# First FFN's norm moved later: token square sums, norm matmul bank, ScalarE and VectorE issue order, and the lower-bound setup

A Trainium2 kernel in raw Bass, reviewed for correctness before it was run.

## The reference

~~~python
import jax, jax.numpy as jnp
from jax import lax
import numpy as np
D_MODEL = 1024
BATCH = 1
SEQ = 512
DEPTH = 2
DEC_BATCH = 8
DEC_SEQ = 4
PAST_LEN = 4096
PAGE_SIZE = 128
N_MIXERS = 2
N_GLA = (DEPTH + 1) // 2
N_HGRN = DEPTH // 2
CHUNK = 64
GLA_HEADS = 4
GLA_KEY_DIM = D_MODEL // 2
GLA_VAL_DIM = D_MODEL
GLA_DK = GLA_KEY_DIM // GLA_HEADS
GLA_DV = GLA_VAL_DIM // GLA_HEADS
GLA_GATE_RANK = 16
GLA_GATE_NORM = 16.0
HGRN_EXPAND = 128
HGRN_HEADS = D_MODEL // HGRN_EXPAND
HGRN_F_DIM = D_MODEL
HGRN_I_DIM = D_MODEL
HGRN_DF = HGRN_F_DIM // HGRN_HEADS
HGRN_DI = HGRN_I_DIM // HGRN_HEADS
D_FF = 2816
PLE_DIM = 256
RMS_EPS = 1e-6
kernel_name = 'hybrid_gla_hgrn2_macaron_step'
def rms_norm(x, w):
    xf = x.astype(jnp.float32)
    y = xf * lax.rsqrt(jnp.mean(xf * xf, axis=-1, keepdims=True) + RMS_EPS)
    return (y * w.astype(jnp.float32)).astype(x.dtype)
def swiglu(h, w_gu, w_down):
    gate, up = jnp.split(h @ w_gu, 2, axis=-1)
    return (jax.nn.silu(gate) * up) @ w_down
def chunked_gated_linear_recurrence(q, k, v, g, s0, scale):
    B, T, H, K = q.shape
    V = v.shape[-1]
    c = min(CHUNK, T)
    n = -(-T // c)
    pad = n * c - T
    f32 = jnp.float32
    q, k, v, g = (a.astype(f32) for a in (q, k, v, g))
    if pad:
        pw = ((0, 0), (0, pad), (0, 0), (0, 0))
        q, k, v, g = (jnp.pad(a, pw) for a in (q, k, v, g))
    to_chunks = lambda a: jnp.moveaxis(a.reshape(B, n, c, H, a.shape[-1]), 1, 0)
    mask = jnp.tril(jnp.ones((c, c), dtype=bool))[None, :, :, None, None]
    def step(S, inp):
        qc, kc, vc, gc = inp
        b = jnp.cumsum(gc, axis=1)
        rel = b[:, :, None] - b[:, None, :]
        decay = jnp.exp(jnp.where(mask, rel, -jnp.inf))
        attn = jnp.einsum('bthk,bshk,btshk->bhts', qc, kc, decay) * scale
        o_intra = jnp.einsum('bhts,bshv->bthv', attn, vc)
        o_inter = jnp.einsum('bthk,bhkv->bthv', qc * jnp.exp(b), S) * scale
        b_last = b[:, -1]
        k_dec = kc * jnp.exp(b_last[:, None] - b)
        S_new = S * jnp.exp(b_last)[..., None] + jnp.einsum('bshk,bshv->bhkv', k_dec, vc)
        return S_new, o_intra + o_inter
    S, o = lax.scan(step, s0.astype(f32), (to_chunks(q), to_chunks(k), to_chunks(v), to_chunks(g)))
    o = jnp.moveaxis(o, 0, 1).reshape(B, n * c, H, V)[:, :T]
    return o, S.astype(s0.dtype)
def gla_mixer(u, w_in, w_gk_up, b_gk, gn, w_out, s0):
    B, T, _ = u.shape
    z = u @ w_in
    cuts = np.cumsum([GLA_KEY_DIM, GLA_KEY_DIM, GLA_VAL_DIM, GLA_VAL_DIM]).tolist()
    q, k, v, g, r = jnp.split(z, cuts, axis=-1)
    gk = jax.nn.log_sigmoid((r @ w_gk_up + b_gk).astype(jnp.float32)) / GLA_GATE_NORM
    heads = lambda a, d: a.reshape(B, T, GLA_HEADS, d)
    o, s = chunked_gated_linear_recurrence(heads(q, GLA_DK), heads(k, GLA_DK), heads(v, GLA_DV),
                                           heads(gk, GLA_DK), s0, GLA_DK ** -0.5)
    o = rms_norm(o.astype(u.dtype), gn) * jax.nn.silu(heads(g, GLA_DV))
    return o.reshape(B, T, GLA_VAL_DIM) @ w_out, s
def hgrn2_mixer(u, w_in, gn, w_out, lb, s0):
    B, T, _ = u.shape
    z = u @ w_in
    cuts = [HGRN_F_DIM, 2 * HGRN_F_DIM, 2 * HGRN_F_DIM + HGRN_I_DIM]
    q, f, i, g = jnp.split(z, cuts, axis=-1)
    q = jax.nn.silu(q)
    f = f.astype(jnp.float32)
    log_f = jnp.logaddexp(jnp.log(lb), jnp.log1p(-lb) + jax.nn.log_sigmoid(f))
    k = (1.0 - lb) * jax.nn.sigmoid(-f)
    heads = lambda a, d: a.reshape(B, T, HGRN_HEADS, d)
    o, s = chunked_gated_linear_recurrence(heads(q, HGRN_DF), heads(k, HGRN_DF), heads(i, HGRN_DI),
                                           heads(log_f, HGRN_DF), s0, 1.0)
    o = rms_norm(o.astype(u.dtype), gn) * jax.nn.silu(heads(g, HGRN_DI))
    return o.reshape(B, T, HGRN_I_DIM) @ w_out, s
def trunk(x, p, st_gla, st_hgrn, ffn1_norm, ffn1_w_gu, ffn1_w_down, mix_norm,
          gla_w_in, gla_w_gk_up, gla_b_gk, gla_gn, gla_w_out,
          hgrn_w_in, hgrn_gn, hgrn_w_out, hgrn_lower_bounds,
          ffn2_norm, ffn2_w_gu, ffn2_w_down, ple_norm, ple_w_gate, ple_w_proj, final_norm):
    lbs = jax.nn.softmax(hgrn_lower_bounds.astype(jnp.float32), axis=0)
    lbs = jnp.cumsum(lbs, axis=0) - lbs[0]
    new_gla, new_hgrn = [], []
    h = x
    for li in range(DEPTH):
        h = h + 0.5 * swiglu(rms_norm(h, ffn1_norm[li]), ffn1_w_gu[li], ffn1_w_down[li])
        u = rms_norm(h, mix_norm[li])
        j = li // N_MIXERS
        if li % N_MIXERS == 0:
            m, s = gla_mixer(u, gla_w_in[j], gla_w_gk_up[j], gla_b_gk[j], gla_gn[j], gla_w_out[j], st_gla[j])
            new_gla.append(s)
        else:
            m, s = hgrn2_mixer(u, hgrn_w_in[j], hgrn_gn[j], hgrn_w_out[j], lbs[li], st_hgrn[j])
            new_hgrn.append(s)
        h = h + m
        h = h + 0.5 * swiglu(rms_norm(h, ffn2_norm[li]), ffn2_w_gu[li], ffn2_w_down[li])
        gate = jax.nn.sigmoid(rms_norm(h, ple_norm[li]) @ ple_w_gate[li])
        h = h + gate * (p[li] @ ple_w_proj[li])
    return rms_norm(h, final_norm), jnp.stack(new_gla), jnp.stack(new_hgrn)
def setup_inputs(seed: int = 0) -> dict:
    key = jax.random.key(seed)
    ks = iter(jax.random.split(key, 40))
    nrm = lambda shape, scale: jax.random.normal(next(ks), shape, jnp.float32) * scale
    gain = lambda shape: 1.0 + nrm(shape, 0.02)
    D = D_MODEL
    gla_in_w = 2 * GLA_KEY_DIM + 2 * GLA_VAL_DIM + GLA_GATE_RANK
    hgrn_in_w = 2 * HGRN_F_DIM + 2 * HGRN_I_DIM
    return {
        'x_prompt': nrm((BATCH, SEQ, D), 1.0),
        'x_sample': nrm((DEC_BATCH, DEC_SEQ, D), 1.0),
        'state_gla': nrm((N_GLA, DEC_BATCH, GLA_HEADS, GLA_DK, GLA_DV), 0.5),
        'state_hgrn': nrm((N_HGRN, DEC_BATCH, HGRN_HEADS, HGRN_DF, HGRN_DI), 0.5),
        'p_prompt': nrm((DEPTH, BATCH, SEQ, PLE_DIM), 1.0),
        'p_sample': nrm((DEPTH, DEC_BATCH, DEC_SEQ, PLE_DIM), 1.0),
        'ffn1_norm': gain((DEPTH, D)),
        'ffn1_w_gu': nrm((DEPTH, D, 2 * D_FF), D ** -0.5),
        'ffn1_w_down': nrm((DEPTH, D_FF, D), D_FF ** -0.5),
        'mix_norm': gain((DEPTH, D)),
        'gla_w_in': nrm((N_GLA, D, gla_in_w), D ** -0.5),
        'gla_w_gk_up': nrm((N_GLA, GLA_GATE_RANK, GLA_KEY_DIM), GLA_GATE_RANK ** -0.5),
        'gla_b_gk': nrm((N_GLA, GLA_KEY_DIM), 0.1),
        'gla_gn': gain((N_GLA, GLA_DV)),
        'gla_w_out': nrm((N_GLA, GLA_VAL_DIM, D), GLA_VAL_DIM ** -0.5),
        'hgrn_w_in': nrm((N_HGRN, D, hgrn_in_w), D ** -0.5),
        'hgrn_gn': gain((N_HGRN, HGRN_DI)),
        'hgrn_w_out': nrm((N_HGRN, HGRN_I_DIM, D), HGRN_I_DIM ** -0.5),
        'hgrn_lower_bounds': nrm((DEPTH, HGRN_F_DIM), 0.1),
        'ffn2_norm': gain((DEPTH, D)),
        'ffn2_w_gu': nrm((DEPTH, D, 2 * D_FF), D ** -0.5),
        'ffn2_w_down': nrm((DEPTH, D_FF, D), D_FF ** -0.5),
        'ple_norm': gain((DEPTH, D)),
        'ple_w_gate': nrm((DEPTH, D, D), D ** -0.5),
        'ple_w_proj': nrm((DEPTH, PLE_DIM, D), PLE_DIM ** -0.5),
        'final_norm': gain((D,)),
    }
def reference(x_prompt, x_sample, state_gla, state_hgrn, p_prompt, p_sample,
              ffn1_norm, ffn1_w_gu, ffn1_w_down, mix_norm,
              gla_w_in, gla_w_gk_up, gla_b_gk, gla_gn, gla_w_out,
              hgrn_w_in, hgrn_gn, hgrn_w_out, hgrn_lower_bounds,
              ffn2_norm, ffn2_w_gu, ffn2_w_down, ple_norm, ple_w_gate, ple_w_proj, final_norm):
    weights = (ffn1_norm, ffn1_w_gu, ffn1_w_down, mix_norm,
               gla_w_in, gla_w_gk_up, gla_b_gk, gla_gn, gla_w_out,
               hgrn_w_in, hgrn_gn, hgrn_w_out, hgrn_lower_bounds,
               ffn2_norm, ffn2_w_gu, ffn2_w_down, ple_norm, ple_w_gate, ple_w_proj, final_norm)
    bp = x_prompt.shape[0]
    zero_gla = jnp.zeros((N_GLA, bp, GLA_HEADS, GLA_DK, GLA_DV), jnp.float32)
    zero_hgrn = jnp.zeros((N_HGRN, bp, HGRN_HEADS, HGRN_DF, HGRN_DI), jnp.float32)
    y_prompt, gla_prompt, hgrn_prompt = trunk(x_prompt, p_prompt, zero_gla, zero_hgrn, *weights)
    y_sample, gla_sample, hgrn_sample = trunk(x_sample, p_sample, state_gla, state_hgrn, *weights)
    return (y_prompt, y_sample, gla_prompt, gla_sample, hgrn_prompt, hgrn_sample)
_drawn_inputs = setup_inputs
def setup_inputs(seed=0):
    import zlib
    import numpy as np
    out = dict(_drawn_inputs(seed))
    spreads = {}
    factors = {'ffn1_norm': 3.729,
     'gla_gn': 15.034,
     'hgrn_gn': 57.296,
     'ffn2_norm': 6.566,
     'ple_norm': 64.0,
     'final_norm': 7.773}
    for name, (base, spread) in spreads.items():
        noise = np.random.default_rng([zlib.crc32(name.encode()), seed]).standard_normal(out[name].shape)
        drawn = base * np.exp(spread * noise) if base else spread * noise
        out[name] = __import__('jax').numpy.asarray(drawn.astype(out[name].dtype))
    for name, factor in factors.items():
        out[name] = (out[name] * factor).astype(out[name].dtype)
    return out
~~~

## The kernel before

This version passed the check below.

Parts that the change does not touch are left out, as marked.

~~~python
from contextlib import ExitStack
import concourse.bass as bass
from concourse import mybir
ALU = mybir.AluOpType
ACT = mybir.ActivationFunctionType
F32 = mybir.dt.float32
F32R = mybir.dt.float32r
U32 = mybir.dt.uint32
P = 128
D = 1024
KT_D = D // P
T_PROMPT = 512
N_SEQ, T_SEQ = 8, 4
T_SAMPLE = N_SEQ * T_SEQ
T = T_PROMPT + T_SAMPLE
HALF = T // 2
F_FF = 2816
NF = F_FF // P
PLE = 256
EPS = 1e-6
RING = 4
UNIT = 1024
ROW_GN = 9 * KT_D
ROW_BGK = ROW_GN + 3
ROW_LB = ROW_BGK + 4
VROWS = ROW_LB + 2 * KT_D
N_VEC_LOADS = 9
N_LN = 12
DOWN_KT = [(0, 8), (8, 16), (16, 22)]
PLAIN = 2
NK = NF - PLAIN
KH = KT_D // 2
UP_UNITS = 2 * PLAIN
XPARTS = 4
DOWN_UNITS = 3 * KT_D
FFN_UNITS = UP_UNITS + DOWN_UNITS
CHUNK = 128
NCH = T_PROMPT // CHUNK
LEVELS = 7
REP = P // T_SAMPLE
LASTTILE = T - P
SROW = P - T_SAMPLE
VCOLS = 512
GLA_UNITS = [13, 12]
HGRN_UNITS = [16, 16]
OUT_UNITS = 8
PLE_GATE_UNITS, PLE_PROJ_UNITS = 8, 2
PLE_ORDER = [0, 1, None, None, 2, 3, 4, 5, 6, 7]
START = {}
# ... lines 50 to 62 left out
N_UNITS = _n
# ... lines 64 to 95 left out
GROUPS = [Group(gi) for gi in range(4)]
N_STATE = [0]
# ... lines 98 to 100 left out
N_HEADS = [0, 2, 4, 8, 12]
N_KD = [0, 1, 2, 4, 6]
SEQ_PARTS = [(0, 1, 2), (3, 4, 5), (6, 7)]
US_BANKS = [0, 6, 7]
V_BANKS = [0, 1, 2, 3, 7]
OUT_BANKS = [2, 4, 2, 4, 2, 0, 4, 6]
# ... lines 107 to 109 left out
def _build(nc, a, o, ctx):
    def sb(name, shape, dt=F32, where=ctx):
        return where.enter_context(nc.sbuf_tensor(name, shape, dt))
    ps = ctx.enter_context(nc.psum_tensor("ps", [P, 8, 512], F32))
    psf = ps[:].rearrange("p b n -> p (b n)")
    H = sb("h_resid", [P, KT_D, T])
    UH = sb("u_high", [P, KT_D, T], F32R)
    UL = sb("u_low", [P, KT_D, T], F32R)
    RAW = sb("w_raw", [P, RING, UNIT])
    WH = sb("w_high", [P, RING, UNIT], F32R)
    WL = sb("w_low", [P, RING, UNIT], F32R)
# ... lines 121 to 125 left out
    SEL = sb("sample_rows", [P, 2, T_SAMPLE])
# ... lines 127 to 134 left out
    DEC = sb("decay_chunk", [P, 4, NCH])
    DECS = sb("decay_seq", [P, 4, N_SEQ])
    with ExitStack() as region:
        HH = sb("hid_high", [P, NF, T], F32R, region)
        HL = sb("hid_low", [P, NF, T], F32R, region)
    with ExitStack() as region:
        sb("al6_free", [P, NF * T - 4 * 512 - 8 * KH * HALF], F32, region)
        SUM = sb("w_sums", [P, 4, 512], F32, region)
        TD = sb("u_diffs", [P, 4, 2, KH * HALF], F32R, region)
        HID = sb("hidden", [P, NF, T], F32, region)
    with ExitStack() as region:
        sb("al7_free", [P, NF * T - 8 * KH * HALF], F32, region)
        TDF = sb("u_diffs_full", [P, 4, 2, KH * HALF], F32, region)
    with ExitStack() as region:
        XIN = sb("x_tok", [P, 5, D], F32, region)
    with ExitStack() as region:
        YF = sb("y_feat", [P, KT_D, T], F32, region)
        YT = sb("y_tok", [P, 5, D], F32, region)
    with ExitStack() as region:
        PIN = sb("p_tok", [P, 5, PLE], F32, region)
        PH = sb("p_high", [P, 2, T], F32R, region)
        PL = sb("p_low", [P, 2, T], F32R, region)
        PT = sb("p_feat", [P, 2, T], F32, region)
        GT = sb("ple_gate", [P, KT_D, T], F32, region)
        PX = sb("ple_proj", [P, KT_D, T], F32, region)
    with ExitStack() as region:
        OHB = sb("o_high_b", [P, 4, T], F32R, region)
    with ExitStack() as region:
        Q = sb("q", [P, 4 * T], F32, region)
        K = sb("k", [P, 4 * T], F32, region)
        G = sb("gate_sum", [P, 4 * T], F32, region)
        V = sb("v_tok", [P, 5, VCOLS], F32, region)
        AT = sb("attn", [P, 16, P], F32, region)
        ATS = sb("attn_s", [P, 4, T_SAMPLE], F32, region)
        OG = sb("out_gate", [P, KT_D, T], F32, region)
        KTb = sb("k_tilde", [P, 2, 8 * P], F32, region)
        QTb = sb("q_tilde", [P, 2, 8 * P], F32, region)
        EX = sb("ex", [P, 4 * T], F32, region)
        EP = sb("ex_chunk", [P, 4 * T], F32, region)
    with ExitStack() as region:
# ... lines 175 to 177 left out
        KD = sb("kdec_tok", [P, 16, P], F32, region)
        S0 = sb("states_s", [P, N_SEQ, VCOLS], F32, region)
        sb("al_pad", [P, 2 * 8 * P + 4 * T - N_SEQ * VCOLS], F32, region)
        ST = sb("states", [P, 4, VCOLS], F32, region)
    with ExitStack() as region:
# ... lines 183 to 185 left out
        OL = sb("o_low", [P, KT_D, T], F32R, region)
    with ExitStack() as region:
        sb("al2_q", [P, 4 * T], F32, region)
        ORS = sb("head_rstd", [P, 4, T], F32, region)
    with ExitStack() as region:
        for nm, w in (("al4_q", 4 * T), ("al4_k", 4 * T), ("al4_g", 4 * T), ("al4_v", 5 * VCOLS)):
            sb(nm, [P, w], F32, region)
        OHA = sb("o_high_a", [P, 4, T], F32R, region)
    with ExitStack() as region:
        for nm, w in (("al5_q", 4 * T), ("al5_k", 4 * T), ("al5_g", 4 * T), ("al5_v", 5 * VCOLS)):
            sb(nm, [P, w], F32, region)
        GX = sb("gate_tmp", [P, 4 * T], F32, region)
    ROWS = rstd[0:VROWS, 0:P]
# ... lines 199 to 216 left out
    s = {n: ctx.enter_context(nc.semaphore(n)) for n in names}
    raw_sem = [s["raw0"], s["raw1"], s["raw2"], s["raw3"]]
    x_sem = [s["x_in0"], s["x_in1"], s["x_in2"], s["x_in3"]]
    def pair(b):
        return ps[:, b:b + 2, 0:HALF]
    def halves(ap):
        return ap.rearrange("p (a b) -> p a b", a=2)
    def tile_of(t3, m):
# ... lines 225 to 233 left out
    RT = OG[:, KT_D - 1, :]
    LLB, L1M = lbd[:, 3, :], lbd[:, 1, :]
    WUP = KTb[:, 1, 0:512]
    KTS = tU[:, 0:P]
    QTS = tU[:, P:2 * P].rearrange("p (i t) -> p i t", i=2)
    SQ = G[:, 2 * T:2 * T + 1024].rearrange("p (i n) -> p i n", i=2)
# ... lines 240 to 242 left out
    KR = tG[:, 0:4 * P].rearrange("p (h j t) -> p h j t", h=4, j=REP)
# ... lines 244 to 272 left out
    DK, EQ = EX[:, 0:2 * T], EX[:, 2 * T:4 * T]
# ... lines 274 to 278 left out
    def pair_slots(base, k):
        n = (base + 2 * k) % RING
        return (n, n + 1) if n < RING - 1 else (0, RING - 1)
    def pair_loads(base, F, k, slot):
        n = base + (slot - base) % RING
        return 16 * (n // RING + 1 + (NK // 2) * F + k // 2 + 1)
    def loads(n):
        return 16 * (n // RING + 1 + (NK // 2) * sum(n >= START["ffn", f] + UP_UNITS for f in range(4)))
    def half_slot(w, base, h, n=1):
        return w[:, (base + h // 2) % RING, (h % 2) * 512:(h % 2) * 512 + n * 512]
    def nth(F, per, k, i):
        return per * (NK * F + k) + i
    def prod_no(F, k, i):
        n = 7 * k + {"P1": 0, "P6": 2, "P2": 3, "P7": 4, "P5": 5, "P4": 6, "P3": 8}[i]
        return 7 * NK * F + min(max(n, 1), 7 * NK)
    block = ctx.enter_context(nc.Block())
    @block.sync
    def _(sp):
        def load_unit(base, i, j, src, nkt, width):
            n = base + j
            slot = n % RING
            if n >= RING:
                sp.wait_ge(s["lo_made"], n - RING + 1)
            sp.dma_start(RAW[:, slot, 0:nkt * width].rearrange("p (k n) -> p k n", k=nkt), src)\
              .then_inc(raw_sem[slot], 16)
        def cols(w, k0, k1, c0, n):
            v = w.rearrange("(k p) n -> p k n", p=P)
            return v[:, k0:k1, bass.ds(c0, n)]
        def ffn(F):
            l, base = F // 2, START["ffn", F]
            gu, dn = w_gu[F % 2][l], w_dn[F % 2][l]
# ... lines 310 to 405 left out
    def _(pe):
# ... lines 407 to 409 left out
        def unit_ready(n):
            pe.wait_ge(s["lo_made"], n + 1)
        def products(slot, nk, k0, kt_total, bank, xh, xl, m0=0, kw=P, before=None, w0=0, cut=HALF, read=None):
            for k in range(nk):
                kk = k0 + k
                if before is not None:
                    before(kk)
                for part, (wk, x) in enumerate((("h", xh), ("h", xl), ("l", xh))):
                    for hf, (t0, t1) in enumerate(((0, cut), (cut, T))):
                        mm = pe.matmul(ps[:, bank + hf, 0:t1 - t0], weights(slot, w0 + k, wk, m0, P, kw),
                                       x[:, kk - w0, t0:t1],
                                       start=(kk == 0 and part == 0), stop=(kk == kt_total - 1 and part == 2))
                if read is not None and k < nk - 1:
                    mm.then_inc(read, 1)
            return mm
        def wait_u(e):
            def before(kk):
                pe.wait_ge(s["u_done"], 8 * e + kk + 1)
            return before
        def norm(e, by_token=False):
            pe.wait_ge(s["ssq_added"], 8 * e + 8)
            pe.wait_ge(s["h_done"], 8 * e + 7)
            sums = ssq if e else tG
            for hf in range(2):
                mm = pe.matmul(ps[:, 4 + hf, 0:HALF], ones[:, :], sums[:, hf * HALF:(hf + 1) * HALF], start=True, stop=True)
            if by_token:
                for c in range(5):
                    t0 = c * P if c < 4 else LASTTILE
                    mm = pe.matmul(ps[:, 4, 300 + c:301 + c], ssq[:, t0:t0 + P], ones[:, 0:1], start=True, stop=True)
            mm.then_inc(s["norm_mm"], 1)
        def ffn(F):
            base, e = START["ffn", F], 2 * F
            down = base + UP_UNITS
            def chunk(f):
                bank = 4 * f
                if f == 0 and e == 0:
                    pe.wait_ge(s["h_done"], 5)
                elif f == 0:
                    pe.wait_ge(s["h_done"], 8 * e + 6)
                else:
                    pe.wait_ge(s["h_done"], 8 * e + 8)
                    pe.wait_ge(s["rstd_done"], e + 1)
                for up in range(2):
                    n = base + 2 * f + up
                    unit_ready(n)
                    products(n % RING, KT_D, 0, KT_D, bank + 2 * up, UH, UL,
                             before=wait_u(e) if f == 0 else None).then_inc(s["mm_units"], 1)
                    if f == 0 and up == 0:
                        norm(e)
            def block_of(x, kh, th):
                return lambda k: x[:, kh * KH + k, th * HALF:(th + 1) * HALF]
            def diff(t):
                return [lambda k, p=p: TD[:, t, p, k * HALF:(k + 1) * HALF] for p in range(2)]
            def product(h, xh, xl, bank, start):
                for k in range(KH):
                    for part, (w, x) in enumerate(((WH, xh), (WH, xl), (WL, xh))):
                        mm = pe.matmul(ps[:, bank, 0:HALF], half_slot(w, base, h)[:, k * P:(k + 1) * P], x(k),
                                       start=start and k == 0 and part == 0, stop=k == KH - 1 and part == 2,
                                       skip_group_check=True)
                mm.then_inc(s["prod_mm"], 1)
            def last_product(k):
                pe.wait_ge(s["sum_lo"], nth(F, 5, k, 5))
                pe.wait_ge(s["prod_out"], nth(F, 4, k, 2))
# ... lines 473 to 475 left out
            for k in range(NK):
                b = 4 * (k % 2)
                if k < PLAIN:
                    pe.wait_ge(s["tg_done"], PLAIN * F + k + 1)
                    pe.wait_ge(s["up_evicted"], PLAIN * F + k + 1)
                else:
                    pe.wait_ge(s["prod_out"], nth(F, 4, k - 2, 4))
# ... lines 483 to 516 left out
        def feature_tile(gr, j, n):
# ... lines 518 to 521 left out
            elif gr.g == 0 and j == 2:
                pe.wait_ge(s["h_done"], 8 * e + 8)
                pe.wait_ge(s["rstd_done"], e + 1)
                pe.wait_ge(s["feat_out"], gr.feat0 + j - 1)
            elif j == gr.nfeat:
# ... lines 527 to 546 left out
            products(n % RING, KT_D, 0, KT_D, b, UH, UL,
                     before=wait_u(e) if j == 0 and gr.g == 0 else None,
                     cut=T_PROMPT // 2 if gr.has_r <= j < gr.nfeat else HALF).then_inc(s["mm_units"], 1)
            if j == 0 and gr.g == 0:
                norm(e, True)
# ... lines 552 to 777 left out
        def ple(l):
            n = START["ple", l]
            e = 4 * l + 3
            for i, m in enumerate(PLE_ORDER):
# ... lines 782 to 801 left out
                if m is None:
                    for j in range(4 * (i - 2), 4 * (i - 2) + 4):
                        if j == 0:
                            pe.wait_ge(s["p_lo"], 2 * l + 2)
                            pe.wait_ge(s["rstd_done"], e + 1)
                        elif j in (2, 3):
                            pe.wait_ge(s["ple_t"], 8 * l + j - 1)
# ... lines 809 to 858 left out
        for c in range(3, 5):
            if c == 3:
                pe.wait_ge(s["ln_done"], N_LN)
            else:
                pe.wait_ge(s["y_out_v"], 1)
# ... lines 864 to 867 left out
    def _(act):
        def high(n):
            slot = n % RING
            act.wait_ge(raw_sem[slot], loads(n))
            F = sum(n >= START["ffn", f] + UP_UNITS for f in range(4)) - 1
# ... lines 873 to 878 left out
        def square_out(e, m):
            act.wait_ge(s["h_done"], 8 * e + m + 1)
            act.wait_ge(s["ssq_added"], 8 * e + m - 1)
            act.activation((tG, tU)[m % 2][:, :], H[:, m, :], ACT.Square).then_inc(s["sq_done"], 1)
        def scaled_out(m):
            act.activation(YF[:, m, :], H[:, m, :], ACT.Copy, scale=gain_of(8, m)).then_inc(s["y_even"], 1)
# ... lines 885 to 889 left out
        def tile_out(e, m, mc):
            act.wait_ge(s["h_done"], m + (8 * e + 1))
            if not isinstance(m, int) or 8 * e + m >= 2:
                act.wait_ge(s["ssq_added"], m + (8 * e - 1))
            if not isinstance(m, int):
                act.wait_ge(s["pool_const"], 1)
            if e < 8:
                act.activation(flat_of(UH, m), flat_of(H, m), ACT.Copy,
                               scale=gain_of(e, m)).then_inc(s["uh_done"], 1)
            act.activation((tG, tU)[mc % 2][:, :], flat_of(H, m), ACT.Square).then_inc(s["sq_done"], 1)
        def gain_of(e, m):
            return gains[:, gain_row(e), m:m + 1] if isinstance(m, int) else \
                gains[:, gain_row(e), bass.ds(m, 1)]
        def norm(e, by_token=False):
            act.preload_act_table_set("natural_log_exp_and_others")
            act.wait_ge(s["norm_mm"], e + 1)
            if by_token:
                act.activation(rstdT[:, :], ps[:, 4, 300:305], ACT.Ln, bias=consts[:, 0:1], scale=1.0 / D).then_inc(s["ln_done"], 1)
            act.activation(halves(rstd[:, :]), pair(4), ACT.Ln, bias=consts[:, 0:1], scale=1.0 / D).then_inc(s["ln_done"], 1)
            done = e + 1 + (e > 0) + (e > 4)
            act.wait_ge(s["ln_done"], done)
            if by_token:
                act.activation(rstdT[:, :], rstdT[:, :], ACT.Exp, scale=-0.5)
            act.activation(rstd[:, :], rstd[:, :], ACT.Exp, scale=-0.5).then_inc(s["rstd_done"], 1)
        def ffn(F):
            base, e = START["ffn", F], 2 * F
            def wait_raw(k, i):
                slot = pair_slots(base, k)[i]
                act.wait_ge(raw_sem[slot], pair_loads(base, F, k, slot))
                return slot
            def wait_free(k, before, plain):
                if k == 0:
                    act.wait_ge(s["mm_units"], base + plain + 1)
                else:
                    act.wait_ge(s["prod_mm"], prod_no(F, k - 1, before))
            def high_rows(k):
                g = wait_raw(k, 0)
                wait_free(k, "P2", 0)
# ... lines 928 to 945 left out
            def part_copy(k, i):
                b = 4 * (k % 2) + i
                act.wait_ge(s["prod_mm"], prod_no(F, k, ("P1", "P6")[i]))
                if k >= 2:
                    act.wait_ge(s["prod_out"], nth(F, 4, k - 2, 4))
                act.activation(ps[:, b + 1, 0:HALF], ps[:, b, 0:HALF], ACT.Copy).then_inc(s["part_copied"], 1)
            def part7(k):
                act.wait_ge(s["prod_mm"], prod_no(F, k, "P7"))
                if k:
                    act.wait_ge(s["prod_out"], nth(F, 4, k - 1, 3))
                act.activation(P7, ps[:, 4 * (k % 2) + 3, 0:HALF], ACT.Copy).then_inc(s["part_copied"], 1)
            def up_out(f):
                if f or F:
                    act.wait_ge(s["hid_mul"], NF * F + f)
                act.wait_ge(s["mm_units"], base + 2 * f + 2)
                act.wait_ge(s["pool_const"], 1)
                act.activation(halves(tU[:, :]), pair(4 * f + 2), ACT.Copy, scale=-1.0).then_inc(s["up_evicted"], 1)
            def silu(f):
                if f < PLAIN:
                    act.wait_ge(s["tg_done"], PLAIN * F + f + 1)
                else:
                    act.wait_ge(s["prod_out"], nth(F, 4, f - PLAIN, 4))
                act.activation(tG[:, :], tG[:, :], ACT.Silu).then_inc(s["silu_done"], 1)
            def hid_high(f):
                act.wait_ge(s["hid_mul"], NF * F + f + 1)
                if f >= 2:
                    act.wait_ge(s["sum_lo"], nth(F, 5, NK - 1, 5))
                if f >= 6:
                    act.wait_ge(s["prod_mm"], prod_no(F, NK - 1, ("P7", "P6", "P5", "P4")[(f - 6) // 4]))
                act.activation(HH[:, f, :], HID[:, f, :], ACT.Copy).then_inc(s["hid_hi"], 1)
            high(base + 2)
            high(base + 3)
            for i in range(KH):
                act.wait_ge(s["h_done"], 8 * e + i + 1)
                act.activation(SUM[:, i, 0:HALF], H[:, i, 0:HALF], ACT.Copy, scale=gain_of(e, i)).then_inc(s["b11_made"], 1)
            norm(e)
            for i, (t, sign) in enumerate(((T1, -1.0), (T2, -1.0), (T3, 1.0), (T4, -1.0))):
                act.wait_ge(s["diff_u"], 16 * F + 4 * i + 4)
                act.activation(TD[:, t, 0, :], TDF[:, t, 1, :], ACT.Copy, scale=sign).then_inc(s["diff_hi"], 1)
            high_rows(0)
            up_out(0)
            silu(0)
            high_sum2(0)
            high_sums(0)
            for k in range(NK):
                high_corner(k)
                if k == 0:
                    up_out(1)
                    silu(1)
                part_copy(k, 0)
                high_sum4(k)
                if k:
                    silu(k + PLAIN - 1)
                part_copy(k, 1)
                if k + 1 < NK:
                    high_rows(k + 1)
# ... lines 1002 to 1071 left out
        def values_out(gr, tiles):
            act.wait_ge(s["mm_units"], gr.v_unit + 4)
            act.wait_ge(s["rstd_done"], gr.norm + 1)
            for c in tiles:
                if c < 4:
# ... lines 1077 to 1103 left out
        def level_keys(gr, l):
            gi, gs = gr.gi, gr.gate_scale
            act.wait_ge(s["diff_made"], (LEVELS - 1) * gi + l)
            dk = DK[:, 0:gr.NH * (2 * P + 16 * (l == 1))]
            act.activation(dk, dk, ACT.Exp, scale=gs).then_inc(s["ek_made"], 1)
        def level_out(gr, l):
            gi, NH = gr.gi, gr.NH
# ... lines 1111 to 1130 left out
        def gate_end(gr):
# ... lines 1132 to 1135 left out
            act.wait_ge(s["gd_made"], k)
            act.activation(ex, ex, ACT.Abs).then_inc(s["gd_abs"], 1)
            act.wait_ge(s["gd_abs"], k)
            act.activation(ex, ex, ACT.Exp, scale=-1.0).then_inc(s["gd_exp"], 1)
            act.wait_ge(s["gd_exp"], k)
            act.activation(ex, ex, ACT.Ln, bias=consts[:, 1:2]).then_inc(s["gd_ln"], 1)
            act.wait_ge(s["kx_made"], k)
            act.activation(kk, kk, ACT.Exp).then_inc(s["k_made"], 1)
        def log_sigmoid_tail(gr, x):
            k = gr.gi + 1
            ex = GX[:, 0:gr.NH * T]
            act.preload_act_table_set("natural_log_exp_and_others")
            act.activation(ex, x, ACT.Abs).then_inc(s["gate_abs"], 1)
            act.wait_ge(s["gate_abs"], k)
            act.activation(ex, ex, ACT.Exp, scale=-1.0).then_inc(s["gate_exp"], 1)
            act.wait_ge(s["gate_exp"], k)
            act.activation(ex, ex, ACT.Ln, bias=consts[:, 1:2]).then_inc(s["gate_ln"], 1)
        def mix(gr):
            gi, NH = gr.gi, gr.NH
# ... lines 1155 to 1157 left out
            act.wait_ge(s["gate_made"], (LEVELS + 1) * (gi + 1))
            act.activation(EP[:, 0:NH * T], G[:, 0:NH * T], ACT.Exp, scale=gs).then_inc(s["chunk_exp"], 1)
            act.wait_ge(s["ksuf_made"], 2 * gi + 2)
            act.activation(EX[:, 0:NH * T], EX[:, 0:NH * T], ACT.Exp, scale=gs).then_inc(s["ksuf_exp"], 1)
            act.activation(DEC[:, 0:NH, :].rearrange("p h (a r) -> p (h a) r", r=2), view(G, P - 1, [(2 * P, 2 * NH), (1, 2)]),
                           ACT.Exp, scale=gs).then_inc(s["dec_made"], 1)
            ends = samples(G, gr).rearrange("p (x l) -> p x l", l=T_SEQ)[:, :, T_SEQ - 1]
            act.activation(DECS[:, 0:NH, :].rearrange("p h b -> p (h b)"), ends, ACT.Exp, scale=gs).then_inc(s["dec_made"], 1)
            level_out(gr, LEVELS - 1)
            for part in range(NH // 2):
# ... lines 1168 to 1195 left out
            act.activation(ORS[:, 0:NH, T_PROMPT:T], ps[:, 1, P:P + NH * T_SAMPLE].rearrange("p (h t) -> p h t", h=NH),
                           ACT.Ln, bias=consts[:, 0:1], scale=1.0 / gr.V).then_inc(s["var_ln"], 1)
            act.wait_ge(s["var_ln"], 2 * gi + 2)
            for h in range(NH):
                act.activation(ORS[:, h, :], ORS[:, h, :], ACT.Exp, scale=-0.5).then_inc(s["ors_made"], 1)
        def out_high(l):
            for j in range(4):
# ... lines 1203 to 1261 left out
        def x_out(m):
            act.wait_ge(s["x_turned"], m + 1)
            act.wait_ge(s["h_done"], m)
            act.activation(H[:, m, :], psf[:, 1024 * (m % 4):1024 * (m % 4) + T], ACT.Copy).then_inc(s["h_done"], 1)
        def square(c):
            rows = P if c < 4 else T_SAMPLE
            x = XIN[0:rows, c, :]
            act.activation(x, x, ACT.Square, accum_out=rstdT[0:rows, c:c + 1]).then_inc(s["sq_done"], 4 if c == 4 else 1)
        def square_sums(c):
            rows = P if c < 4 else T_SAMPLE
            turn = mirror if c % 2 else ident
            act.activation(tG[0:rows, c * P:c * P + rows], turn[0:rows, 0:rows], ACT.Copy, scale=rstdT[0:rows, c:c + 1])\
               .then_inc(s["ssq_added"], 4 if c == 4 else 1)
        for m in range(KT_D):
            if m % 2:
                x_out(m)
            if m == 0:
                act.wait_ge(s["vec_made"], 1)
            act.wait_ge(s["h_done"], m + 1)
            high_out(0, m)
            if m in (1, 6):
                high(m // 6)
        for c in range(5):
            square(c)
        act.wait_ge(s["tail_zero"], 1)
        act.wait_ge(s["sq_done"], 8)
        for c in range(5):
            square_sums(c)
        act.wait_ge(s["lb_a"], 1)
        act.activation(lbd[:, 1, :], lbd[:, 0, :], ACT.Abs).then_inc(s["lb_b"], 1)
        act.wait_ge(s["lb_b"], 1)
        act.activation(lbd[:, 2, :], lbd[:, 1, :], ACT.Exp, scale=-1.0).then_inc(s["lb_b"], 1)
        act.wait_ge(s["lb_b"], 2)
        act.activation(lbd[:, 5, :], lbd[:, 2, :], ACT.Ln, bias=consts[:, 1:2]).then_inc(s["lb_c"], 1)
        for l in range(2):
            ffn(2 * l)
            for g in range(2):
                features(GROUPS[2 * l + g])
                mix(GROUPS[2 * l + g])
            out_proj(l)
            ffn(2 * l + 1)
            ple(l)
        act.preload_act_table_set("natural_log_exp_and_others")
        act.wait_ge(s["norm_mm"], 9)
        act.activation(rstdT[:, 0:4], ps[:, 6, 0:4], ACT.Ln, bias=consts[:, 0:1], scale=1.0 / D).then_inc(s["ln_done"], 1)
        act.activation(rstdT[0:T_SAMPLE, 4:5], ps[0:T_SAMPLE, 6, 4:5], ACT.Ln, bias=consts[0:T_SAMPLE, 0:1], scale=1.0 / D)\
           .then_inc(s["ln_done"], 1)
        act.wait_ge(s["ln_done"], N_LN)
        act.activation(rstdT[:, 0:4], rstdT[:, 0:4], ACT.Exp, scale=-0.5).then_inc(s["rstd_done"], 1)
        act.activation(rstdT[0:T_SAMPLE, 4:5], rstdT[0:T_SAMPLE, 4:5], ACT.Exp, scale=-0.5).then_inc(s["rstd_done"], 1)
        act.wait_ge(s["rstd_done"], 10)
        for c in (1, 3):
            act.wait_ge(s["y_turned"], c + 1)
            act.activation(YT[:, c, :], psf[:, 1024 * c:1024 * c + D], ACT.Copy, scale=rstdT[:, c:c + 1]).then_inc(s["y_out_a"], 1)
    @block.vector
    def _(dve):
# ... lines 1318 to 1333 left out
        def ffn(F):
            base, e = START["ffn", F], 2 * F
            t1, t2 = slice(0, HALF), slice(HALF, T)
            def gate_out(f):
                if f or F:
                    dve.wait_ge(s["hid_mul"], NF * F + f)
                dve.wait_ge(s["mm_units"], base + 2 * f + 2)
                dve.wait_ge(s["rstd_done"], e + 1)
                dve.tensor_tensor(halves(tG[:, :]), pair(4 * f), halves(rstd[:, :]), ALU.mult).then_inc(s["tg_done"], 1)
            def diffs():
                def td(t, i):
                    return TDF[:, t, 1, i * HALF:(i + 1) * HALF]
                for i in range(KH):
                    dve.wait_ge(s["b11_made"], 4 * F + i + 1)
                    dve.scalar_tensor_tensor(out=td(T1, i), in0=H[:, i, t2], scalar=gains[:, gain_row(e), i:i + 1],
                                             in1=SUM[:, i, 0:HALF], op0=ALU.mult, op1=ALU.subtract).then_inc(s["diff_u"], 1)
                for i in range(KH):
                    dve.wait_ge(s["diff_u"], 16 * F + i + 1)
                    dve.scalar_tensor_tensor(out=td(T2, i), in0=H[:, KH + i, t2], scalar=gains[:, gain_row(e), KH + i:KH + i + 1],
                                             in1=td(T1, i), op0=ALU.mult, op1=ALU.subtract).then_inc(s["diff_u"], 1)
                for i in range(KH):
                    dve.wait_ge(s["diff_u"], 16 * F + 4 + i + 1)
                    dve.tensor_tensor(td(T3, i), td(T2, i), SUM[:, i, 0:HALF], ALU.subtract).then_inc(s["diff_u"], 1)
                for i in range(KH):
                    dve.scalar_tensor_tensor(out=td(T4, i), in0=H[:, KH + i, t1], scalar=gains[:, gain_row(e), KH + i:KH + i + 1],
                                             in1=td(T2, i), op0=ALU.mult, op1=ALU.subtract).then_inc(s["diff_u"], 1)
            def diffs_low():
                dve.wait_ge(s["diff_u"], 16 * F + 16)
                for i, (t, sign) in enumerate(((T1, -1.0), (T2, -1.0), (T3, 1.0), (T4, -1.0))):
                    dve.wait_ge(s["diff_hi"], 4 * F + i + 1)
                    dve.scalar_tensor_tensor(out=TD[:, t, 1, :], in0=TDF[:, t, 1, :], scalar=sign,
                                             in1=TD[:, t, 0, :].bitcast(F32), op0=ALU.mult, op1=ALU.subtract)\
                       .then_inc(s["diff_lo"], 1)
            def sums(k):
                g, u = pair_slots(base, k)
                for slot in (g, u):
# ... lines 1370 to 1376 left out
                dve.tensor_tensor(SUM[:, S3:S1 + 1, :], corners,
                                  RAW[:, u, 0:512].rearrange("p (o n) -> p o n", o=1).to_broadcast([P, 2, 512]), ALU.add)\
                   .then_inc(s["sums_made"], 1)
            def sum2(k):
                g, u = pair_slots(base, k)
                dve.wait_ge(s["sums_made"], nth(F, 3, k, 1))
# ... lines 1383 to 1385 left out
            def sum4(k):
# ... lines 1387 to 1390 left out
                dve.tensor_tensor(SUM[:, S4, :], SUM[:, S2, :], RAW[:, g, 512:1024], ALU.add).then_inc(s["sums_made"], 1)
            def low_part(k, i):
                g, u = pair_slots(base, k)
                h, n, src = ((0, 2, RAW[:, g, :]), (4, 1, SUM[:, S2, :]),
# ... lines 1395 to 1399 left out
            def out11(k):
                dve.wait_ge(s["hid_mul"], NF * F + PLAIN + k)
                dve.wait_ge(s["prod_mm"], prod_no(F, k, "P2"))
                dve.tensor_tensor(tG[:, t1], ps[:, 4 * (k % 2), 0:HALF], rstd[:, t1], ALU.mult).then_inc(s["prod_out"], 1)
            def out22(k):
                b = 4 * (k % 2)
                dve.wait_ge(s["prod_mm"], prod_no(F, k, "P5"))
                dve.wait_ge(s["part_copied"], nth(F, 3, k, 3))
                dve.tensor_tensor(tU[:, t2], ps[:, b + 1, 0:HALF], P7, ALU.add).then_inc(s["prod_out"], 1)
            def out21(k):
                b = 4 * (k % 2)
                dve.wait_ge(s["prod_mm"], prod_no(F, k, "P4"))
                dve.tensor_tensor(tU[:, t1], ps[:, b + 2, 0:HALF], P7, ALU.add).then_inc(s["prod_out"], 1)
            def out12(k):
                dve.wait_ge(s["prod_mm"], prod_no(F, k, "P3"))
                dve.tensor_tensor(tG[:, t2], ps[:, 4 * (k % 2) + 1, 0:HALF], rstd[:, t2], ALU.mult).then_inc(s["prod_out"], 1)
            def last_hidden():
                dve.wait_ge(s["prod_out"], nth(F, 4, NK - 1, 4))
                dve.wait_ge(s["silu_done"], NF * (F + 1))
                dve.wait_ge(s["hid_mul"], NF * (F + 1) - 1)
                dve.tensor_tensor(HID[:, NF - 1, :], tG[:, :], tU[:, :], ALU.mult).then_inc(s["hid_mul"], 1)
            def hid_low(f):
                dve.wait_ge(s["hid_hi"], NF * F + f + 1)
                dve.tensor_tensor(HL[:, f, :], HID[:, f, :], HH[:, f, :].bitcast(F32), ALU.subtract).then_inc(s["hid_done"], 1)
            low(base + 2)
            low(base + 3)
            diffs()
            gate_out(0)
            diffs_low()
            sums(0)
            sum2(0)
            low_part(0, 0)
            low_part(0, 1)
            gate_out(1)
            for k in range(NK):
                if k:
                    out21(k - 1)
                low_part(k, 2)
                low_part(k, 3)
                sum4(k)
                if k:
                    out12(k - 1)
                low_part(k, 4)
                if k + 1 < NK:
                    sums(k + 1)
                    sum2(k + 1)
                    low_part(k + 1, 0)
# ... lines 1447 to 1468 left out
            for m in range(KT_D):
# ... lines 1470 to 1476 left out
                dve.wait_ge(s["down_scaled"], KT_D * F + m + 1)
                dve.tensor_tensor(tile_of(H, m), pair(b), tile_of(H, m), ALU.add).then_inc(s["h_done"], 1)
                tile_low(e + 1, m)
        def feature_out(gr, j, n, dst, scale=None):
            dve.wait_ge(s["mm_units"], n + 1)
            dve.wait_ge(s["rstd_done"], gr.norm + 1)
            src = pair(gr.feat_bank(j))
            if scale is None:
                dve.tensor_tensor(halves(dst), src, halves(rstd[:, :]), ALU.mult).then_inc(s["feat_out"], 1)
            else:
                dve.scalar_tensor_tensor(out=halves(dst), in0=src, scalar=scale, in1=halves(rstd[:, :]),
                                         op0=ALU.mult, op1=ALU.mult).then_inc(s["feat_out"], 1)
        def head_out(gr, j, n, t, h, scale):
            dve.wait_ge(s["mm_units"], n + 1)
            dve.wait_ge(s["rstd_done"], gr.norm + 1)
            b = gr.feat_bank(j)
            for dst, src, r in ((prompt_of(t, h).rearrange("p (a n) -> p a n", a=2), ps[:, b:b + 2, 0:2 * P], halves(rstd[:, 0:T_PROMPT])),
# ... lines 1494 to 1507 left out
        def features(gr):
# ... lines 1509 to 1512 left out
            if gr.gi == 1:
                dve.wait_ge(s["x_out"], 4)
                dve.tensor_copy(halves(G[:, 0:2 * T_PROMPT]), OG[:, 6:8, 0:T_PROMPT])
                dve.tensor_copy(halves(samples(G, gr)), OG[:, 6:8, T_PROMPT:T]).then_inc(s["x_made"], 1)
                dve.wait_ge(s["x_made"], 1)
            for j, (dst, h, scale) in enumerate(dests):
# ... lines 1519 to 1575 left out
        def diagonal(gr):
            dve.wait_ge(s["diag_mm"], gr.gi + 1)
            X = gr.NH * NCH
# ... lines 1579 to 1581 left out
        def level_out(gr, l):
# ... lines 1583 to 1586 left out
            if l == 0:
                S = T_SAMPLE
# ... lines 1589 to 1602 left out
            if l < 2:
                S = T_SAMPLE
# ... lines 1605 to 1763 left out
        def out_proj(l):
# ... lines 1765 to 1768 left out
            for m in range(KT_D):
# ... lines 1770 to 1772 left out
                dve.wait_ge(s["mm_units"], START["out", l] + m + 1)
                dve.tensor_tensor(tile_of(H, m), pair(OUT_BANKS[m]), tile_of(H, m), ALU.add).then_inc(s["h_done"], 1)
                tile_low(e, m)
                if m in (1, 2):
                    sequences(last, m)
        def ple(l):
# ... lines 1779 to 1784 left out
            for i, m in enumerate(PLE_ORDER):
# ... lines 1786 to 1794 left out
                if m is not None:
# ... lines 1796 to 1804 left out
                    dve.wait_ge(s["mm_units"], n + i + 1)
                    dve.wait_ge(s["rstd_done"], e + 1)
                    dve.tensor_tensor(halves(GT[:, m, :]), pair(2 * (m % 4)), halves(rstd[:, :]), ALU.mult).then_inc(s["ple_t"], 1)
                    if m == 0:
                        for kt in range(2):
# ... lines 1810 to 1812 left out
                for j in range(4 * (i - 2), 4 * (i - 2) + 4):
                    if j % 4 == 3:
                        dve.wait_ge(s["mm_units"], n + i + 1)
                    else:
                        dve.wait_ge(s["ple_mm"], 6 * l + 3 * (j // 4) + j % 4 + 1)
                    dve.tensor_copy(halves(PX[:, j, :]), pair(2 * ((j + 2) % 4))).then_inc(s["p_out"], 1)
            if l == 0:
                tile_low(e + 1, 4)
# ... lines 1821 to 1824 left out
            if l == 0:
                ahead(n + len(PLE_ORDER) - 1)
        dve.memset(ones[:, :], 1.0).then_inc(s["dve_const"], 1)
        def x_out(m):
            dve.wait_ge(s["x_turned"], m + 1)
# ... lines 1830 to 1842 left out
        dve.wait_ge(s["vec_made"], 1)
        dve.tensor_tensor(lbd[:, 0, :], lbr[:, 0, :], lbr[:, 1, :], ALU.subtract).then_inc(s["lb_a"], 1)
        dve.wait_ge(s["masks_made"], 3)
        dve.tensor_tensor(seqmask[:, :, 0:2], seqmask[:, :, 0:2], seqmask[:, :, 2:4], ALU.add).then_inc(s["seqmask_made"], 1)
        dve.wait_ge(s["seqmask_made"], 1)
        dve.tensor_tensor(seqmask[:, :, 0:1], seqmask[:, :, 0:1], seqmask[:, :, 1:2], ALU.add).then_inc(s["seqmask_made"], 1)
        dve.wait_ge(s["lb_a"], 1)
        dve.tensor_scalar(lbd[:, 4, :], lbd[:, 0, :], -1.0, None, ALU.mult).then_inc(s["lb_a"], 1)
        def bounds():
            dve.wait_ge(s["lb_a"], 2)
            dve.wait_ge(s["lb_c"], 1)
            dve.scalar_tensor_tensor(out=LLB, in0=lbd[:, 4, :], scalar=0.0, in1=lbd[:, 5, :], op0=ALU.min, op1=ALU.subtract)\
# ... lines 1855 to 1877 left out
    def _(pool):
# ... lines 1879 to 1944 left out
        for l in range(LEVELS):
            L = 1 << l
# ... lines 1947 to 1973 left out
_INS = ["x_prompt", "x_sample", "state_gla", "state_hgrn", "p_prompt", "p_sample", "ffn1_norm", "ffn1_w_gu",
# ... lines 1975 to 1977 left out
_OUTS = [("y_p", (1, T_PROMPT, D)), ("y_s", (N_SEQ, T_SEQ, D)), ("gla_p", (1, 1, 4, 128, 256)),
         ("gla_s", (1, N_SEQ, 4, 128, 256)), ("hgrn_p", (1, 1, 8, 128, 128)), ("hgrn_s", (1, N_SEQ, 8, 128, 128))]
def kernel(**inputs):
# ... lines 1981 to 1986 left out
    for name in _INS:
        x = _np.ascontiguousarray(inputs[name])
        arrays[f"in_{name}_dram"] = x
        a[name] = nc.dram_tensor(f"in_{name}_dram", x.shape, _mybir.dt.from_np(x.dtype), kind="ExternalInput").ap()
    for name, shape in _OUTS:
        o[name] = nc.dram_tensor(f"out_{name}_dram", shape, _mybir.dt.float32, kind="ExternalOutput").ap()
# ... lines 1993 to 1996 left out
~~~

## The change

The change takes the first norm's token square sums and the lower-bound logarithms off ScalarE's start-up path, so that the first FFN's matmuls and input differences can begin sooner. For `e == 0`, ScalarE makes the `SUM` copies first, then the token sums, then evicts the first up-projection. TensorE runs the norm matmul after the second gate unit, into banks 2 and 3, which that eviction has freed. VectorE fills its wait for `rstd` with the first weight sums and low differences, and the lower-bound work moves behind the first FFN.

~~~diff
--- before.py
+++ after.py
@@ -290,8 +290,10 @@
         return per * (NK * F + k) + i
     def prod_no(F, k, i):
         n = 7 * k + {"P1": 0, "P6": 2, "P2": 3, "P7": 4, "P5": 5, "P4": 6, "P3": 8}[i]
         return 7 * NK * F + min(max(n, 1), 7 * NK)
+    def norm_bank(e):
+        return 4 if e else 2
     block = ctx.enter_context(nc.Block())
     @block.sync
     def _(sp):
         def load_unit(base, i, j, src, nkt, width):
@@ -428,11 +430,13 @@
             return before
         def norm(e, by_token=False):
             pe.wait_ge(s["ssq_added"], 8 * e + 8)
             pe.wait_ge(s["h_done"], 8 * e + 7)
+            if e == 0:
+                pe.wait_ge(s["up_evicted"], 1)
             sums = ssq if e else tG
             for hf in range(2):
-                mm = pe.matmul(ps[:, 4 + hf, 0:HALF], ones[:, :], sums[:, hf * HALF:(hf + 1) * HALF], start=True, stop=True)
+                mm = pe.matmul(ps[:, norm_bank(e) + hf, 0:HALF], ones[:, :], sums[:, hf * HALF:(hf + 1) * HALF], start=True, stop=True)
             if by_token:
                 for c in range(5):
                     t0 = c * P if c < 4 else LASTTILE
                     mm = pe.matmul(ps[:, 4, 300 + c:301 + c], ssq[:, t0:t0 + P], ones[:, 0:1], start=True, stop=True)
@@ -447,15 +451,16 @@
                 elif f == 0:
                     pe.wait_ge(s["h_done"], 8 * e + 6)
                 else:
                     pe.wait_ge(s["h_done"], 8 * e + 8)
-                    pe.wait_ge(s["rstd_done"], e + 1)
+                    if e:
+                        pe.wait_ge(s["rstd_done"], e + 1)
                 for up in range(2):
                     n = base + 2 * f + up
                     unit_ready(n)
                     products(n % RING, KT_D, 0, KT_D, bank + 2 * up, UH, UL,
                              before=wait_u(e) if f == 0 else None).then_inc(s["mm_units"], 1)
-                    if f == 0 and up == 0:
+                    if up == 0 and f == (0 if e else 1):
                         norm(e)
             def block_of(x, kh, th):
                 return lambda k: x[:, kh * KH + k, th * HALF:(th + 1) * HALF]
             def diff(t):
@@ -904,9 +909,9 @@
             act.preload_act_table_set("natural_log_exp_and_others")
             act.wait_ge(s["norm_mm"], e + 1)
             if by_token:
                 act.activation(rstdT[:, :], ps[:, 4, 300:305], ACT.Ln, bias=consts[:, 0:1], scale=1.0 / D).then_inc(s["ln_done"], 1)
-            act.activation(halves(rstd[:, :]), pair(4), ACT.Ln, bias=consts[:, 0:1], scale=1.0 / D).then_inc(s["ln_done"], 1)
+            act.activation(halves(rstd[:, :]), pair(norm_bank(e)), ACT.Ln, bias=consts[:, 0:1], scale=1.0 / D).then_inc(s["ln_done"], 1)
             done = e + 1 + (e > 0) + (e > 4)
             act.wait_ge(s["ln_done"], done)
             if by_token:
                 act.activation(rstdT[:, :], rstdT[:, :], ACT.Exp, scale=-0.5)
@@ -977,14 +982,22 @@
             high(base + 3)
             for i in range(KH):
                 act.wait_ge(s["h_done"], 8 * e + i + 1)
                 act.activation(SUM[:, i, 0:HALF], H[:, i, 0:HALF], ACT.Copy, scale=gain_of(e, i)).then_inc(s["b11_made"], 1)
-            norm(e)
+            if e:
+                norm(e)
+            else:
+                token_sums()
+                up_out(0)
             for i, (t, sign) in enumerate(((T1, -1.0), (T2, -1.0), (T3, 1.0), (T4, -1.0))):
                 act.wait_ge(s["diff_u"], 16 * F + 4 * i + 4)
                 act.activation(TD[:, t, 0, :], TDF[:, t, 1, :], ACT.Copy, scale=sign).then_inc(s["diff_hi"], 1)
-            high_rows(0)
-            up_out(0)
+            if e:
+                high_rows(0)
+                up_out(0)
+            else:
+                norm(e)
+                high_rows(0)
             silu(0)
             high_sum2(0)
             high_sums(0)
             for k in range(NK):
@@ -1280,22 +1293,26 @@
             act.wait_ge(s["h_done"], m + 1)
             high_out(0, m)
             if m in (1, 6):
                 high(m // 6)
-        for c in range(5):
-            square(c)
-        act.wait_ge(s["tail_zero"], 1)
-        act.wait_ge(s["sq_done"], 8)
-        for c in range(5):
-            square_sums(c)
-        act.wait_ge(s["lb_a"], 1)
-        act.activation(lbd[:, 1, :], lbd[:, 0, :], ACT.Abs).then_inc(s["lb_b"], 1)
-        act.wait_ge(s["lb_b"], 1)
-        act.activation(lbd[:, 2, :], lbd[:, 1, :], ACT.Exp, scale=-1.0).then_inc(s["lb_b"], 1)
-        act.wait_ge(s["lb_b"], 2)
-        act.activation(lbd[:, 5, :], lbd[:, 2, :], ACT.Ln, bias=consts[:, 1:2]).then_inc(s["lb_c"], 1)
+        def token_sums():
+            for c in range(5):
+                square(c)
+            act.wait_ge(s["tail_zero"], 1)
+            act.wait_ge(s["sq_done"], 8)
+            for c in range(5):
+                square_sums(c)
+        def lower_bounds():
+            act.wait_ge(s["lb_a"], 1)
+            act.activation(lbd[:, 1, :], lbd[:, 0, :], ACT.Abs).then_inc(s["lb_b"], 1)
+            act.wait_ge(s["lb_b"], 1)
+            act.activation(lbd[:, 2, :], lbd[:, 1, :], ACT.Exp, scale=-1.0).then_inc(s["lb_b"], 1)
+            act.wait_ge(s["lb_b"], 2)
+            act.activation(lbd[:, 5, :], lbd[:, 2, :], ACT.Ln, bias=consts[:, 1:2]).then_inc(s["lb_c"], 1)
         for l in range(2):
             ffn(2 * l)
+            if l == 0:
+                lower_bounds()
             for g in range(2):
                 features(GROUPS[2 * l + g])
                 mix(GROUPS[2 * l + g])
             out_proj(l)
@@ -1423,13 +1440,20 @@
                 dve.tensor_tensor(HL[:, f, :], HID[:, f, :], HH[:, f, :].bitcast(F32), ALU.subtract).then_inc(s["hid_done"], 1)
             low(base + 2)
             low(base + 3)
             diffs()
-            gate_out(0)
-            diffs_low()
-            sums(0)
-            sum2(0)
-            low_part(0, 0)
+            if e:
+                gate_out(0)
+                diffs_low()
+                sums(0)
+                sum2(0)
+                low_part(0, 0)
+            else:
+                sums(0)
+                sum2(0)
+                diffs_low()
+                gate_out(0)
+                low_part(0, 0)
             low_part(0, 1)
             gate_out(1)
             for k in range(NK):
                 if k:
~~~

## The check

The check is the build for the chip, then a run in the instruction-level simulator with its race detector on. The run must end, and the outputs must be finite and agree with the reference within bounds. The ways it can end:

A. it passes
B. a data race: two accesses to the same memory (SBUF, PSUM or DRAM) that nothing orders, a PSUM bank conflict among them
C. a semaphore race: a wait that different increments can meet, or an increment or clear that is not ordered with a wait and can change what the wait sees
D. deadlock or hang: instructions wait on each other for ever, whether the build finds the cycle, the simulator stops, or the run times out
E. NaN or inf turns up in an output or on the way
F. wrong values: finite, but they differ from the reference by more than the check allows
G. a read of memory that was never written or still holds another tile's data, or an access out of bounds
H. the build refuses the kernel: no space, an operand or instruction that the hardware rules do not allow, or a check of the builder such as low-precision accumulation
I. the chip stops the program with an error

## The review, before the run

**Overlaid SBUF (highest risk).** `XIN`, `SUM` with `TD`, and `TDF` live in separate `ExitStack` regions opened and closed in turn. The padding tensors (`al6_free`, `al7_free`) show that all regions share one base. In elements per partition, with T = 544, HALF = 272 and KH = 4:
- `XIN` is `[P, 5, D]`, so it covers 0–5120. Tile 1 is 1024–2048, tile 2 is 2048–3072 and tile 4 is 4096–5120.
- `al6_free` is 11968 − 2048 − 8704 = 1216, so `SUM` covers 1216–3264.
- `TD` and `TDF` both cover 3264–11968. `TDF[:, 0, 1, :]` is 4352–5440.

The old ScalarE order was every `square(c)`, `wait_ge(s["sq_done"], 8)`, `square_sums`, and only then the `SUM` copies. `XIN` was dead before `SUM` was written. VectorE's `diffs()` waits on `b11_made`, so it also came after the squares.

The new order is the `SUM` copies, then `token_sums()`. The four copies write 1216–1488, 1728–2000, 2240–2512 and 2752–3024. The first two lie in `XIN` tile 1 and the last two in tile 2. Three conflicts follow.
- `act.activation(x, x, ACT.Square, accum_out=...)` for c = 1 and 2 reads words that the copies have just replaced. No wait on `b11_made` separates the two ScalarE instructions. Elsewhere the kernel waits on ScalarE's own results, as with `ln_done` and `gd_abs`.
- The same Square works in place, so it writes over `SUM`. Meanwhile `diffs()` reads `SUM[:, i, 0:HALF]` as `in1` for T1 and T3. Its only guard is `b11_made`, incremented by the copy, before the square. Nothing orders VectorE's read against ScalarE's write.
- `td(t, i)` for the t with index 0 writes 4352–5440 on VectorE. `square(4)` reads and writes 4096–5120 on partitions 0–31. They share 4352–5120, again unordered.

Even with a lucky interleaving the values are wrong. The token sums for tiles 1 and 2 would include gained feature values in place of x, or the differences would use squared data. Those values are finite, and the race detector should speak first.

**PSUM banks 2 and 3.** Chunk 0's up unit writes them, `up_out(0)` reads them, and the new `pe.wait_ge(s["up_evicted"], 1)` orders the norm matmul behind that read. ScalarE's Ln waits on `norm_mm`. The first product round waits on `tg_done` 1, which follows `rstd_done` through `gate_out(0)`. Safe.

**Banks 4–7 in chunk 1.** The norm no longer uses banks 4 and 5 at e = 0, so dropping the `rstd_done` wait there is right. `h_done` 8 still covers the input transposes. Safe.

**Cycles.** ScalarE's `up_out(0)` needs `mm_units` 2, and units 0 and 1 do not need the norm. TensorE's norm needs `ssq_added` 8 (1+1+1+1+4) and `up_evicted` 1, both earlier in ScalarE's stream. ScalarE's norm needs `norm_mm` 1, and its TD copies need `diff_u`, which needs only `b11_made`. VectorE's `diffs_low` needs `diff_hi`, issued before ScalarE's norm. No cycle is visible.

**Counts.** `sq_done`, `ssq_added`, `ln_done`, `up_evicted` and `tg_done` keep their totals. At e = 0 `done` is 1, as before.

**Lower bounds.** `lb_c` now rises after ScalarE's first FFN. `bounds()` on VectorE waits for it, and its call site is not shown. A call before VectorE's first FFN would deadlock; its being a function suggests it runs later.

**VectorE reorder.** `sums(0)` now writes `SUM` right after `diffs()` reads it, without the `diff_u` 16 wait that `diffs_low()` used to supply. Both are on the same queue; this is a lesser doubt.

**tG.** `square_sums` writes it, TensorE's norm reads it, and `gate_out(0)` overwrites it only after `rstd_done`. Safe.

**Names.** `token_sums` is defined before `ffn(0)` is called, so the closure resolves.

Least trust: `token_sums()` placed after the `SUM` copies while `XIN` shares their bytes.

A 2%, B 88%, C 1%, D 3%, E 1%, F 4%, G 1%, H 0%, I 0%.
Forecast: B

## The result

The version failed with a data race.

~~~text
RaceCondition: Single-core race (core 0)
READ(x_tok) without proper synchronization with prior op WRITE(w_sums) which is Activation instruction #26, but this READ is only synchronized with Activation instructions through #22.
Prior Instruction I-19193 : ACT Activation wait:S[h_done]>=1 out=[dt.float32@w_sums_set:[[2048, 128], [1, 272]]] in=[dt.float32@h_resid_set:[[4352, 128], [1, 272]], 0, dt.float32@vectors_set:[[95, 128], [1, 1]], 0] func=ActivationFunctionType.Copy  update:S[b11_made]++1
Current Instruction I-19201 : ACT Activation out=[dt.float32@x_tok_set+1024:[[5120, 128], [1, 1024]], dt.float32@rstd_tok_set+1:[[5, 128], [1, 1]]] in=[dt.float32@x_tok_set+1024:[[5120, 128], [1, 1024]], 0, 1, 0] func=ActivationFunctionType.Square  update:S[sq_done]++1
~~~

## The repair

A later version passed the same check. Against the failing version:

~~~diff
--- before.py
+++ after.py
@@ -140,18 +140,19 @@
     with ExitStack() as region:
         sb("al6_free", [P, NF * T - 4 * 512 - 8 * KH * HALF], F32, region)
         SUM = sb("w_sums", [P, 4, 512], F32, region)
         TD = sb("u_diffs", [P, 4, 2, KH * HALF], F32R, region)
         HID = sb("hidden", [P, NF, T], F32, region)
     with ExitStack() as region:
         sb("al7_free", [P, NF * T - 8 * KH * HALF], F32, region)
         TDF = sb("u_diffs_full", [P, 4, 2, KH * HALF], F32, region)
     with ExitStack() as region:
+        sb("al8_free", [P, 2 * NF * T - 5 * D], F32, region)
         XIN = sb("x_tok", [P, 5, D], F32, region)
     with ExitStack() as region:
         YF = sb("y_feat", [P, KT_D, T], F32, region)
         YT = sb("y_tok", [P, 5, D], F32, region)
     with ExitStack() as region:
         PIN = sb("p_tok", [P, 5, PLE], F32, region)
         PH = sb("p_high", [P, 2, T], F32R, region)
         PL = sb("p_low", [P, 2, T], F32R, region)
         PT = sb("p_feat", [P, 2, T], F32, region)
~~~

## Why

**The fault.** `x_tok` (`XIN`) and `w_sums` (`SUM`) are two names for some of the same SBUF bytes. Each is allocated in its own `with ExitStack() as region:` block, and the blocks start from one base. In fp32 words per partition, counted from that base:

- `XIN` is `[P, 5, D]`, words 0 to 5120. Tile c starts at 1024·c.
- `al6_free` takes 22·544 − 4·512 − 8·4·272 = 1216 words, so `SUM` is 1216 to 3264.

The version before the change kept them apart in time. ScalarE ran the five `square(c)`, then `act.wait_ge(s["sq_done"], 8)`, then `square_sums`. Only inside `ffn(0)` did it write `SUM[:, i, 0:HALF]`. By then the squares were finished and `XIN` was dead.

The change wraps the squares in `token_sums()` and calls it inside `ffn(0)`, after the loop that fills `SUM`. The last readers of `XIN` now come after the first writer of `SUM`.

**How the message comes about.** The prior instruction waits for `S[h_done]>=1` and writes `w_sums_set` at offset 0, 272 words wide. That is the copy with i = 0 and e = 0, and it covers words 1216 to 1488. The current instruction reads `x_tok_set+1024` and puts its accumulator at `rstd_tok_set+1`. That is `square(1)`, words 1024 to 2048.

`square(0)` reads words 0 to 1024, below `SUM`, so it raises nothing. `square(1)` is the first to meet the overlap.

Both instructions are on ScalarE, and no wait on `b11_made` stands between them. The report says the read is synchronised only through Activation #22, and the copy is #26.

**What lies behind the first report.** A wait between the two would not have been enough, because the copy has already replaced x. `square(1)` would sum squares of gained features in part of tile 1. The copies with i = 2 and 3, at words 2240 to 2512 and 2752 to 3024, do the same to tile 2.

The in-place Square also writes over `SUM` while VectorE's `diffs()` reads it behind `b11_made` alone. The block `TDF[:, 0, 1, :]` starts at word 4352, inside `XIN` tile 4, so `diffs()` may meet `square(4)` as well. The run stopped before any of these could be reported.

**The repair.** One line does it: `sb("al8_free", [P, 2 * NF * T - 5 * D], F32, region)`. It pads 23936 − 5120 = 18816 words, so `XIN` now covers 18816 to 23936. That is clear of `SUM` (ending at 3264) and of `TD` and `TDF` (ending at 11968).

`XIN` now lies in the upper part of `HID` (11968 to 23936), from feature tile 12 on, and of `HL`, which has the same range. Those writes come late. The first product waits on `tg_done`, which follows `rstd_done`, the norm matmul, its `ssq_added` wait of 8, and so the squares.

This is a cure and does not merely silence the check: the squares again read x and no longer write into `SUM`. The repair touches nothing else. The norm's new banks, the `up_evicted` wait and the engine reordering all stay in the version that passed, so none of them fails by itself: the new ScalarE order was at fault only together with the shared bytes.

Restoring the old order, with `token_sums()` before the copies, would also separate the two uses, but it gives up part of the intended overlap (not run).

## On a chip

It would do harm on a chip, by the code alone: the four copies are issued before `square(1)` and `square(2)` and replace words of x, so the first norm's sums would come out wrong but finite. The in-place Square could also change `SUM` under VectorE's read. No run on a chip is shown.

## The review in hindsight

The forecast was right and named the pair that the tool reported. The deciding step was to turn the `ExitStack` regions into word ranges and lay the new ScalarE order over them: "The first two lie in `XIN` tile 1 and the last two in tile 2." From there it saw that `act.activation(x, x, ACT.Square, accum_out=...)` for c = 1 follows the copies with no wait on `b11_made`.

It also saw that the values themselves are lost, so that the missing wait is only the first symptom.

There is one real gap. Under "VectorE reorder" it judged the early `sums(0)` only against `diffs()` and called it "a lesser doubt". `sums(0)` writes two full 512-word rows of `SUM` (the write of `sum2(0)` is in lines left out), and `SUM` reaches from word 1216 to 3264 and so into `XIN` tiles 1 to 3. These writes could meet the in-place squares too; their waits are partly in lines left out. The repaired version passed with this VectorE order kept, so the doubt against `diffs()` itself came to nothing.

## What to carry to other kernels

When a change moves work later, list every buffer that the moved work reads or writes and every other name for the same bytes, and compute the ranges. An alias that was safe because one use ended before the other began has to be shown safe again for the new issue order. As this report shows, the race detector can count two instructions on one engine as unordered when no wait that covers the first stands between them. If the later reader needs the old data, a wait between the writer and that reader does not help: keep the old order, or give the buffer other bytes and check who writes those and when.
